# A change to a kernel

A Trainium2 kernel in Tile for eight cores. Each change is traced through the code before it is run; then its result is given, and at the end why.

## The inputs

From the reference program:

~~~python
D_MODEL = 2048
BATCH = 1
SEQ = 256
DEPTH = 1
HEAD_DIM = 128
N_HEADS_A = 8
N_HEADS_B = 8
MIX_WIDTH = (N_HEADS_A + N_HEADS_B) * HEAD_DIM
KV_RANK = 256
IDX_HEADS = 16
IDX_DIM = 64
TOPK_MAX = 256
N_BUCKETS = 32
MAX_DISTANCE = 128
D_FF = 5632
CONV_WIDTH = 3
Q_BLOCK = 128
EPS = 1e-6
COL_SIZES = (
    N_HEADS_A * HEAD_DIM,
    KV_RANK,
    IDX_HEADS * IDX_DIM,
    IDX_DIM,
    IDX_HEADS,
    N_HEADS_B * HEAD_DIM,
    N_HEADS_B * HEAD_DIM,
    N_HEADS_B * HEAD_DIM,
    N_HEADS_B,
)
D_IN = sum(COL_SIZES)
kernel_name = 'hymba_dsa_fox_convffn_layer'
_drawn_inputs = setup_float32
def setup_float32(seed: int = 0) -> dict:
    key = jax.random.key(0)
    ks = jax.random.split(key, 15)
    f32 = jnp.float32
    n = lambda k, s: jax.random.normal(k, s, f32)
    return {
        'x': n(ks[0], (BATCH, SEQ, D_MODEL)),
        'w_in': n(ks[1], (DEPTH, D_MODEL, D_IN)) * D_MODEL ** -0.5,
        'kv_norm_g': 1.0 + 0.02 * n(ks[2], (DEPTH, KV_RANK)),
        'w_uk': n(ks[3], (DEPTH, N_HEADS_A, HEAD_DIM, KV_RANK)) * KV_RANK ** -0.5,
        'w_uv': n(ks[4], (DEPTH, N_HEADS_A, KV_RANK, HEAD_DIM)) * KV_RANK ** -0.5,
        't5_table': 0.5 * n(ks[5], (N_BUCKETS, N_HEADS_A)),
        'fgate_b': 3.0 + 0.1 * n(ks[6], (DEPTH, N_HEADS_B)),
        'w_o': n(ks[7], (DEPTH, MIX_WIDTH, D_MODEL)) * MIX_WIDTH ** -0.5,
        'norm1_g': 1.0 + 0.02 * n(ks[8], (DEPTH, D_MODEL)),
        'norm2_g': 1.0 + 0.02 * n(ks[9], (DEPTH, D_MODEL)),
        'w_up': n(ks[10], (DEPTH, D_MODEL, 2 * D_FF)) * D_MODEL ** -0.5,
        'conv_w': 0.5 * n(ks[11], (DEPTH, CONV_WIDTH, 2 * D_FF)),
        'conv_b': 0.02 * n(ks[12], (DEPTH, 2 * D_FF)),
        'w_down': n(ks[13], (DEPTH, D_FF, D_MODEL)) * D_FF ** -0.5,
        'final_g': 1.0 + 0.02 * n(ks[14], (D_MODEL,)),
    }
def setup_float32(seed=0):
    import zlib
    import numpy as np
    out = dict(_drawn_inputs(seed))
    spreads = {}
    factors = {'kv_norm_g': 8.0, 'fgate_b': 35.696, 'norm2_g': 4.828, 'conv_b': 4.455, 'final_g': 7.749}
    for name, (base, spread) in spreads.items():
        noise = np.random.default_rng([zlib.crc32(name.encode()), seed]).standard_normal(out[name].shape)
        drawn = base * np.exp(spread * noise) if base else spread * noise
        out[name] = __import__('jax').numpy.asarray(drawn.astype(out[name].dtype))
    for name, factor in factors.items():
        out[name] = (out[name] * factor).astype(out[name].dtype)
    return out
def setup_inputs():
    return {k: jnp.asarray(v).astype(jnp.bfloat16) for k, v in setup_float32(0).items()}
~~~

## The kernel

This version passes the check below. Parts that the changes do not touch are left out, as marked.

~~~python
import math
import ml_dtypes
import numpy as np
from concourse import mybir
import concourse.bass as bass
ALL = ("core_a", "core_b", "hbm")
bf = mybir.dt.bfloat16
f16 = mybir.dt.float16
f32 = mybir.dt.float32
A = mybir.AluOpType
F = mybir.ActivationFunctionType
AX = mybir.AxisListType
NEG = -1e30
def input_shard_spec():
    return {
        "w_o": (None, None, ALL),
        "w_down": (None, None, ALL),
        "w_uk": (None, ALL, None, None),
        "fgate_b": (None, ALL),
        "norm2_g": (None, ALL),
        "final_g": (ALL,),
    }
def _buckets():
    n = np.arange(256)
    nf = np.maximum(n, 1).astype(np.float32)
    large = 16 + (np.log(nf / np.float32(16)) / np.float32(math.log(8.0)) * np.float32(16)).astype(np.int32)
    return np.where(n < 16, n, np.minimum(large, 31))
def _consts():
    p = np.arange(128)
    ident = np.eye(128, dtype=np.float32)
# ... lines 31 to 35 left out
    onehot = np.zeros((128, 512), np.float32)
# ... lines 37 to 39 left out
        onehot[b[max(d, 0)], j] = 1.0
# ... lines 41 to 65 left out
def kernel(tc, ins, outs):
# ... lines 67 to 76 left out
    d_bias = nc.dram_tensor("t5scratch", [8, 512], bf)
    pid = nc.sync.partition_id()
    E = mybir.EngineType
# ... lines 80 to 85 left out
    ):
        def psum(shape, dt=f32):
            return PS.tile(shape, dt, name="ps", tag="ps")
        def plong(shape):
            return PL.tile(shape, f32, name="pl", tag="pl")
        shared = {}
        def land(name, shape, dt):
            shared[name] = P.tile(shape, dt, name=name)
            return shared[name]
        rI = land("rI", [128, 8, 32], f32)
        rQ = land("rQ", [128, 8, 64], f16)
        rK = land("rK", [128, 8, 20], f32)
        rV = land("rV", [128, 8, 64], f16)
# ... lines 99 to 107 left out
def _body(nc, tc, ins, out, cc, pid, P, V, W, psum, plong, d_c1, d_rev, d_tri, d_c2, d_c3, d_cm, d_sel, d_bias, rI, rQ, rK, rV, rA, rB, rX, rS, rH, rY):
    paced = []
    def wdma(out, in_, window=4, after=None):
        i = nc.sync.dma_start(out=out, in_=in_)
        paced.append(i.ins.name)
        if len(paced) > window:
            tc.add_manual_dep(i.ins, paced[-1 - window], mybir.DependencyInfo(mybir.DependencyClass.Sync, mybir.DependencyReason.DATA),
                              reason="bounded weight prefetch")
        if after is not None:
            tc.add_manual_dep(i.ins, after.ins.name, mybir.DependencyInfo(mybir.DependencyClass.Sync, mybir.DependencyReason.DATA),
                              reason="leave the DMA engines to the exchange")
    sems = list(cc.sems)
    def gather(dst, src, dt=None):
        sem = sems.pop()
        d, i = (dst[:], src[:]) if dt is None else (dst[:].bitcast(dt), src[:].bitcast(dt))
        inc = cc.remote_dma_broadcast_einops(d, i, remote_sem=sem, repeat="R p f -> S p R f")
        cc.wait_inc(sem, inc, acquire=[dst[:]])
    def alltoall(dst, src):
        sem = sems.pop()
        inc = cc.remote_dma_broadcast_einops(dst[:], src[:], remote_sem=sem, rearrange="R p S f -> S p R f")
        cc.wait_inc(sem, inc, acquire=[dst[:]])
    mm = nc.tensor.matmul
    xb = V.tile([128, 2, 2048], bf, name="xb", offset=40960)
    xr = ins["x"][0].rearrange("(b p) d -> p b d", p=128)
    c1 = P.tile([128, 256], bf, name="c1")
    nc.scalar.dma_start(out=c1[:], in_=d_c1[:, :])
    g1r = P.tile([16, 128], bf, name="g1r")
    nc.scalar.dma_start(out=g1r[:], in_=ins["norm1_g"][0].rearrange("(k p) -> k p", p=128))
    nc.scalar.preload_act_table_set("natural_log_exp_and_others")
    t5 = P.tile([32, 8], bf, name="t5")
    c2 = P.tile([32, 640], bf, name="c2")
    rep2 = P.tile([64, 128], bf, name="rep2")
    c3 = P.tile([128, 96], bf, name="c3")
    selb = P.tile([128, 256], bf, name="selb")
    ident = c1[:, 0:128]
    diagm = c1[:, 128:256]
    rep = c2[:, 0:128]
    onehot = c2[:, 128:640]
    def load_x(q):
        nc.sync.dma_start(out=xb[:, :, q * 512:(q + 1) * 512], in_=xr[:, :, q * 512:(q + 1) * 512])
    wi = ins["w_in"][0].rearrange("(k p) c -> p k c", p=128)
# ... lines 149 to 152 left out
    w43 = P.tile([128, 16, 43], bf, name="w43")
    with nc.allow_non_contiguous_dma(reason="narrow column slices"):
        nc.sync.dma_start(out=w43[:, :, 32:42], in_=wi[:, :, bass.ds(pid * 10 + 2304, 10)])
    def wcol(name, base, off, dma, ks=(0, 4, 8, 12)):
        t = V.tile([128, 16, 128], bf, name=name, offset=off)
        def piece(k, **kw):
            dma(out=t[:, k:k + 4, :], in_=wi[:, k:k + 4, bass.ds(pid * 128 + base, 128)], **kw)
        for k in ks:
            piece(k)
        return t, piece
    waiq, iq_piece = wcol("waiq", 1280, 0, nc.sync.dma_start, (0, 4, 8))
    load_x(3)
    iq_piece(12)
    waq, _ = wcol("waq", 0, 4096, nc.sync.dma_start)
    cm = P.tile([32, 256], bf, name="cm")
    nc.sync.dma_start(out=cm[:], in_=d_cm[bass.ds(pid * 32, 32), :])
    eps = P.tile([128, 1], f32, name="eps")
    nc.vector.memset(eps[:], 1e-6)
    one = P.tile([128, 1], f32, name="one")
    nc.vector.memset(one[:], 1.0)
    ones = P.tile([128, 128], f32, name="ones")
    nc.vector.memset(ones[:], 1.0)
    onesb = P.tile([128, 1], bf, name="onesb")
    nc.vector.memset(onesb[:], 1.0)
    sy = [P.tile([128, 2], f32, name=f"sy{b}") for b in range(2)]
    ug = [P.tile([128, 258], f32, name=f"ug{i}") for i in range(2)]
    for i in range(2):
        nc.vector.memset(sy[i][:], 1.0)
        nc.vector.memset(ug[i][:, 0:2], 0.0)
    nc.gpsimd.dma_start(out=t5[:], in_=ins["t5_table"][:, :])
    nc.gpsimd.dma_start(out=c2[:], in_=d_c2[:, :])
    gpid = nc.gpsimd.partition_id()
    drop = P.tile([64, 256], bf, name="drop")
    nc.gpsimd.memset(drop[:], 0.0)
    identf = P.tile([128, 128], f32, name="identf")
    nc.gpsimd.tensor_copy(identf[:], ident)
    identh = P.tile([128, 128], f16, name="identh")
    nc.gpsimd.tensor_copy(identh[:], ident)
    nc.gpsimd.dma_start(out=c3[:], in_=d_c3[:, :])
    nc.gpsimd.dma_start(out=selb[:], in_=d_sel[bass.ds(gpid * 128, 128), :])
    swp = P.tile([64, 64], f32, name="swp")
    for h in range(2):
        nc.gpsimd.tensor_copy(swp[:, h * 32:(h + 1) * 32], identf[0:64, 32 - h * 32:64 - h * 32])
    self_ = P.tile([128, 2, 128], f32, name="self")
    c3f = P.tile([128, 96], f32, name="c3f")
    nc.gpsimd.tensor_copy(self_[:].rearrange("p a b -> p (a b)"), selb[:])
    nc.gpsimd.tensor_copy(c3f[:], c3[:])
    for h in range(2):
        nc.gpsimd.dma_start(out=rep2[h * 32:(h + 1) * 32, :], in_=d_c2[:, 0:128])
    cwr = P.tile([8, 704], bf, name="cwr")
    for g in range(2):
        nc.gpsimd.dma_start(out=cwr[g * 4:g * 4 + 3, :], in_=ins["conv_w"][0][:, bass.ds(gpid * 704 + g * 5632, 704)])
        nc.gpsimd.dma_start(out=cwr[g * 4 + 3:g * 4 + 4, :], in_=ins["conv_b"][:, bass.ds(gpid * 704 + g * 5632, 704)])
    gfb = P.tile([128, 256], bf, name="gfb")
    nc.gpsimd.dma_start(out=gfb[:], in_=ins["final_g"][:].partition_broadcast(128))
    kvgb = P.tile([128, 2], bf, name="kvgb")
    with nc.allow_non_contiguous_dma(reason="narrow slices"):
        nc.gpsimd.dma_start(out=kvgb[:], in_=ins["kv_norm_g"][0].rearrange("(p b) -> p b", b=2))
    fgb = P.tile([128, 1], bf, name="fgb")
    nc.gpsimd.dma_start(out=fgb[:], in_=ins["fgate_b"][0].partition_broadcast(128))
    rev = P.tile([128, 128], bf, name="rev")
    nc.gpsimd.dma_start(out=rev[:], in_=d_rev[:, :])
    g2r = P.tile([2, 128], bf, name="g2r")
    nc.gpsimd.dma_start(out=g2r[:], in_=ins["norm2_g"][0].rearrange("(k p) -> k p", p=128))
    pg = psum([128, 16], bf)
    nc.tensor.transpose(pg[:], g1r[:], ident[0:16, 0:16])
    g1 = P.tile([128, 16], f32, name="g1")
    nc.vector.tensor_copy(g1[:], pg[:])
    xh = V.tile([128, 16, 256], bf, name="xh", offset=20480)
    xT = V.tile([128, 16, 256], bf, name="xT", offset=28672)
    pk = plong([128, 2, 20])
    pi = plong([128, 256])
    wupC = [P.tile([128, 16, 256], bf, name=f"wupC{g}") for g in range(2)]
    wis = wupC[0][:].rearrange("p k (s c) -> p k s c", s=2)
    w20 = P.tile([128, 16, 2, 10], bf, name="w20")
    ss8 = P.tile([128, 2, 4], f32, name="ss8")
    wupA1 = P.tile([128, 16, 256], bf, name="wupA1")
    junk = wupA1[:].rearrange("p (b q k) c -> p b q (k c)", b=2, q=4)
    def square(b, q, vec=False):
        xq = xb[:, b, q * 512:(q + 1) * 512]
        if vec:
            nc.vector.scalar_tensor_tensor(junk[:, b, q], xq, 1.0, xq, op0=A.mult, op1=A.mult, accum_out=ss8[:, b, q:q + 1])
        else:
            nc.scalar.activation(junk[:, b, q], xq, F.Square, accum_out=ss8[:, b, q:q + 1])
    pts = []
    def transpose_quad(q):
        pt = psum([128, 4, 256], bf)
        pts.append(pt)
        for k in range(4):
            for b in range(2):
                nc.tensor.transpose(pt[:, k, b * 128:(b + 1) * 128], xb[:, b, (q * 4 + k) * 128:(q * 4 + k + 1) * 128], ident)
    def scale_iq(j):
        ks = slice(j * 4, j * 4 + 4)
        wg = W.tile([128, 4, 128], f32, name="wg")
        nc.vector.tensor_tensor(wg[:], waiq[:, ks, :], g1[:, ks].unsqueeze(2).to_broadcast([128, 4, 128]), A.mult)
        nc.scalar.copy(wis[:, ks, 0, :], wg[:])
        nc.vector.tensor_tensor(wis[:, ks, 1, :], wg[:], wis[:, ks, 0, :], A.subtract)
    def idx_quad(q):
        for k in range(q * 4, q * 4 + 4):
            for b in range(2):
                mm(pk[:, b, :], lhsT=xT[:, k, b * 128:(b + 1) * 128], rhs=w20[:, k].rearrange("p s c -> p (s c)"), start=(k + b == 0), stop=(k == 15), skip_group_check=True)
    def iq_quad(q):
        for k in range(q * 4, q * 4 + 4):
            for s in range(2):
                mm(pi[:], lhsT=wis[:, k, s, :], rhs=xT[:, k, :], start=(k + s == 0), stop=(k == 15 and s == 1))
    def proj_part(ps, w, lo, hi):
        for k in range(lo, hi):
            mm(ps[:], lhsT=w[:, k, :], rhs=xh[:, k, :], start=(k == 0), stop=(k == 15))
    def keep_pe_warm(n, w, x):
        pz = psum([128, 512])
        for i in range(n):
            mm(pz[:, 0:x.shape[-1]], lhsT=w, rhs=x, start=True, stop=True)
    for q in range(3):
        transpose_quad(q)
    pv8 = psum([8, 512])
    mm(pv8[:], lhsT=t5[:], rhs=onehot, start=True, stop=True)
    wg2 = P.tile([128, 16, 10], f32, name="wg2")
    square(0, 0)
    nc.scalar.copy(xT[:, 0:4, :], pts[0][:])
    nc.vector.tensor_copy(xT[:, 4:8, :], pts[1][:])
    square(1, 0)
    nc.scalar.copy(xT[:, 8:12, :], pts[2][:])
    nc.vector.tensor_tensor(wg2[:], w43[:, :, 32:42], g1[:].unsqueeze(2).to_broadcast([128, 16, 10]), A.mult)
    nc.vector.tensor_copy(w20[:, :, 0, :], wg2[:])
    nc.vector.tensor_tensor(w20[:, :, 1, :], wg2[:], w20[:, :, 0, :], A.subtract)
    square(0, 1, True)
    scale_iq(0)
    square(1, 1)
    scale_iq(1)
    square(0, 2)
    scale_iq(2)
    square(1, 2)
    keep_pe_warm(3, ident, xb[:, 0, 0:512])
    for q in range(3):
        idx_quad(q)
    iq_quad(0)
    transpose_quad(3)
    iq_quad(1)
    nc.scalar.copy(xT[:, 12:14, :], pts[3][:, 0:2, :])
    nc.vector.tensor_copy(xT[:, 14:16, :], pts[3][:, 2:4, :])
    scale_iq(3)
    idx_quad(3)
    msgK = P.tile([128, 20], f32, name="msgK")
    nc.vector.reduce_sum(msgK[:].rearrange("p (b c) -> p b c", b=2), pk[:].rearrange("p b (s c) -> p b c s", s=2), axis=AX.X)
    gather(rK, msgK)
    iq_quad(2)
    iq_quad(3)
    square(0, 3)
    square(1, 3)
    for k in range(0, 16, 4):
        for j in range(2):
            nc.vector.tensor_scalar(xh[:, k + j, :], xT[:, k + j, :], g1[:, k + j:k + j + 1], None, A.mult)
        if k == 0:
            msgI = P.tile([128, 8, 32], f32, name="msgI")
            cI = nc.scalar.copy(msgI[:].rearrange("p s t -> p (s t)"), pi[:])
            alltoall(rI, msgI)
        for j in range(2, 4):
            nc.scalar.activation(xh[:, k + j, :], xT[:, k + j, :], F.Copy, scale=g1[:, k + j:k + j + 1])
        if k == 0:
            ss1 = P.tile([128, 2], f32, name="ss1")
            nc.vector.reduce_sum(ss1[:], ss8[:], axis=AX.X)
            rstd = P.tile([128, 2], f32, name="rstd")
            def rsqrt(dst, src, n, tag):
                t = W.tile([128, 2], f32, name=f"ln{tag}")
                nc.scalar.activation(t[:], src, F.Ln, scale=1.0 / n, bias=eps[:])
                nc.scalar.activation(dst, t[:], F.Exp, scale=-0.5)
            rsqrt(rstd[:], ss1[:], 2048, "1")
    v8 = P.tile([8, 512], bf, name="v8")
    nc.scalar.copy(v8[:], pv8[:])
    with nc.allow_non_contiguous_dma(reason="narrow slices"):
        wdma(out=w43[:, :, 0:32], in_=wi[:, :, bass.ds(pid * 32 + 1024, 32)], after=cI)
    wuk = P.tile([128, 256], bf, name="wuk")
    nc.sync.dma_start(out=wuk[:], in_=ins["w_uk"][0, 0])
    wbq, _ = wcol("wbq", 2384, 8192, wdma)
    nc.sync.dma_start(out=d_bias[:, :], in_=v8[:])
    wbk, _ = wcol("wbk", 3408, 12288, wdma)
    with nc.allow_non_contiguous_dma(reason="narrow slices"):
        wdma(out=w43[:, :, 42:43], in_=wi[:, :, bass.ds(pid + 5456, 1)])
    biasr = P.tile([128, 2, 256], bf, name="biasr")
    for h in range(4):
        nc.sync.dma_start(out=biasr[h * 32:h * 32 + 32, :, :], in_=_overlap(d_bias, h * 512 + 224 - pid * 32))
    wbv, _ = wcol("wbv", 4432, 16384, wdma)
    tri_ = P.tile([128, 512], bf, name="tri")
    nc.sync.dma_start(out=tri_[:], in_=d_tri[:, :])
    wuv = V.tile([128, 8, 2, 128], bf, name="wuv", offset=36864)
    for h in range(0, 8, 4):
        wdma(out=wuv[:, h:h + 4], in_=ins["w_uv"][0].rearrange("h (p b) d -> p h b d", b=2)[:, h:h + 4])
    xs = P.tile([128, 2, 256], bf, name="xs")
    nc.sync.dma_start(out=xs[:], in_=xr[:, :, bass.ds(pid * 256, 256)])
    pq = psum([128, 256])
    proj_part(pq, waq, 0, 8)
    tri = tri_[:].rearrange("p (c s) -> p c s", c=2)
    delta = c3f[:, 0:32]
    hsel = c3f[:, 32:96].rearrange("p (c h) -> p c h", c=4)
    kk = P.tile([128, 2, 80], f32, name="kk")
    rKv = rK[:].rearrange("p r (b c) -> p b r c", b=2)
    rVv = rV[:].rearrange("p r (b c) -> p b r c", b=2)
    for b in range(2):
        nc.vector.tensor_scalar(kk[:, b, :].rearrange("p (r c) -> p r c", r=8), rKv[:, b], rstd[:, b:b + 1], None, A.mult)
    kk2 = P.tile([128, 2, 2, 64], f32, name="kk2")
    nc.vector.tensor_copy(kk2[:, :, 0, :], kk[:, :, 0:64])
    nc.scalar.copy(kk2[:, :, 1, :], kk[:, :, 0:64])
    pkt = psum([128, 256])
    for b in range(2):
        nc.tensor.transpose(pkt[:, b * 128:(b + 1) * 128], kk2[:, b].rearrange("p u c -> p (u c)"), identf[:])
    kT = P.tile([128, 256], f32, name="kT")
    nc.scalar.copy(kT[:], pkt[:])
    pw = psum([128, 16])
    for b in range(2):
        mm(pw[:], lhsT=self_[:, b, :], rhs=kk[:, b, 64:80], start=(b == 0), stop=(b == 1))
    wsel = P.tile([128, 4, 16], f32, name="wsel")
    nc.vector.tensor_tensor(wsel[:], hsel, pw[:].unsqueeze(1).to_broadcast([128, 4, 16]), A.mult)
    wcl = P.tile([128, 4], f32, name="wcl")
    nc.vector.reduce_sum(wcl[:], wsel[:], axis=AX.X)
    dw = P.tile([128, 4, 32], f32, name="dw")
    nc.vector.tensor_tensor(dw[:], delta.unsqueeze(1).to_broadcast([128, 4, 32]), wcl[:].unsqueeze(2).to_broadcast([128, 4, 32]), A.mult)
    dg = P.tile([128, 2, 128], f32, name="dg")
    for b in range(2):
        nc.vector.tensor_scalar(dg[:, b, :], identf[:], rstd[:, b:b + 1], None, A.mult)
    proj_part(pq, waq, 8, 16)
    psc = plong([64, 128])
    for u in range(2):
        mm(psc[u * 32:(u + 1) * 32, :], lhsT=ident[0:32, 0:32], rhs=cm[:, u * 128:(u + 1) * 128], start=True, stop=False, skip_group_check=True)
    rl = P.tile([128, 4, 256], f32, name="rl")
    for c in range(4):
        hh, rg = c // 2, c % 2
        pd = psum([128, 256])
        mm(pd[:], lhsT=rI[hh * 64:(hh + 1) * 64, rg * 4:(rg + 1) * 4, :].rearrange("p r t -> p (r t)"),
           rhs=kT[hh * 64:(hh + 1) * 64, :], start=True, stop=True)
        if c % 2 == 0:
            nc.scalar.activation(rl[:, c, :], pd[:], F.Relu)
        else:
            nc.vector.tensor_scalar(rl[:, c, :], pd[:], 0.0, None, A.max)
    for c in range(4):
        for u in range(2):
            mm(psc[u * 32:(u + 1) * 32, :], lhsT=dw[:, c, :], rhs=rl[:, c, u * 128:(u + 1) * 128], start=False, stop=(c == 3), skip_group_check=True)
    pb = psum([128, 2, 128])
    for b in range(2):
        mm(pb[:, b, :], lhsT=ones[:], rhs=dg[:, b, :], start=True, stop=True)
    rbc = P.tile([128, 256], f32, name="rbc")
    nc.scalar.copy(rbc[:], pb[:].rearrange("p a b -> p (a b)"))
    qar = W.tile([128, 256], f32, name="t")
    nc.scalar.mul(qar[:], pq[:], 128.0 ** -0.5)
    qa = P.tile([128, 256], f16, name="qa")
    nc.gpsimd.tensor_tensor(qa[:], qar[:], rbc[:], A.mult)
    kvg = P.tile([128, 2], f32, name="kvg")
    nc.gpsimd.tensor_copy(kvg[:], kvgb[:])
    fgf = P.tile([128, 1], f32, name="fgf")
    nc.gpsimd.tensor_copy(fgf[:], fgb[:])
    wk = [P.tile([64, 128], f32, name=f"wk{i}") for i in range(2)]
    top = P.tile([64, 64], f32, name="top")
    cur = psc
    def topk_round(r):
        nonlocal cur
        m8 = top[:, r * 8:(r + 1) * 8]
        nc.vector.max(m8, cur[:])
        if r < 7:
            nc.vector.match_replace(wk[r % 2][:], m8, cur[:], -3e38)
            cur = wk[r % 2]
    pkv = psum([128, 2, 32])
    for b in range(2):
        for k in range(16):
            mm(pkv[:, b, :], lhsT=xh[:, k, b * 128:(b + 1) * 128], rhs=w43[:, k, 0:32], start=(k == 0), stop=(k == 15), skip_group_check=True)
    msgV = P.tile([128, 64], f16, name="msgV")
    for b in range(2):
        nc.scalar.activation(msgV[:, b * 32:(b + 1) * 32], pkv[:, b, :], F.Copy, scale=rstd[:, b:b + 1])
    gather(rV, msgV)
    pbq = psum([128, 256])
    proj_part(pbq, wbq, 0, 16)
    wukv = wuk[:].rearrange("p (r b) -> p b r", b=2)
    msgQ = P.tile([128, 8, 64], f16, name="msgQ")
    msgQv = msgQ[:].rearrange("p s (b t) -> p b s t", b=2)
    for rb in range(2):
        pl = psum([128, 256])
        mm(pl[:], lhsT=wukv[:, rb, :], rhs=qa[:], start=True, stop=True)
        nc.scalar.activation(msgQv[:, rb], pl[:].rearrange("p (s t) -> p s t", s=8), F.Copy, scale=kvg[:, rb:rb + 1])
    alltoall(rQ, msgQ)
    pbk = psum([128, 256])
    proj_part(pbk, wbk, 0, 16)
    ssk = P.tile([128, 2], f32, name="ssk")
    for b in range(2):
        jk = W.tile([128, 256], f32, name="t3")
        nc.scalar.activation(jk[:].rearrange("p (r c) -> p r c", r=8), rVv[:, b], F.Square, accum_out=ssk[:, b:b + 1])
    rsk = P.tile([128, 2], f32, name="rsk")
    rsqrt(rsk[:], ssk[:], 256, "k")
    fqr = W.tile([128, 256], f32, name="t")
    nc.scalar.mul(fqr[:], pbq[:], 128.0 ** -0.5)
    fq = P.tile([128, 256], f16, name="fq")
    nc.gpsimd.tensor_tensor(fq[:], fqr[:], rbc[:], A.mult)
    fkr = W.tile([128, 256], f32, name="t")
    nc.scalar.copy(fkr[:], pbk[:])
    fk = P.tile([128, 256], f16, name="fk")
    nc.gpsimd.tensor_tensor(fk[:], fkr[:], rbc[:], A.mult)
    crow = P.tile([128, 2, 256], f16, name="crow")
    for b in range(2):
        nc.scalar.activation(crow[:, b, :].rearrange("p (r c) -> p r c", r=8), rVv[:, b], F.Copy, scale=rsk[:, b:b + 1])
    crv = crow[:].rearrange("p b (r i) -> p b i r", i=2)
    pf = psum([128, 2])
    for b in range(2):
        for k in range(16):
            mm(pf[:, b:b + 1], lhsT=xh[:, k, b * 128:(b + 1) * 128], rhs=w43[:, k, 42:43], start=(k + b == 0), stop=(k == 15), skip_group_check=True)
    for r in range(4):
        topk_round(r)
    z = P.tile([128, 2], f32, name="z")
    for b in range(2):
        nc.vector.scalar_tensor_tensor(z[:, b:b + 1], pf[:, b:b + 1], rstd[:, b:b + 1], fgf[:], op0=A.mult, op1=A.add)
    az = P.tile([128, 2], f32, name="az")
    nc.vector.scalar_tensor_tensor(az[:], z[:], -1.0, z[:], op0=A.mult, op1=A.max)
    mz = P.tile([128, 2], f32, name="mz")
    nc.vector.tensor_scalar(mz[:], z[:], 0.0, None, A.min)
    topk_round(4)
    topk_round(5)
    pct = psum([128, 2, 256], f16)
    for rb in range(2):
        for b in range(2):
            nc.tensor.transpose(pct[:, rb, b * 128:(b + 1) * 128], crv[:, b, rb, :], identh[:])
    cT = P.tile([128, 2, 256], f16, name="cT")
    nc.scalar.copy(cT[:], pct[:])
    rQc = P.tile([128, 2, 256], f16, name="rQc")
    nc.gpsimd.tensor_copy(rQc[:].rearrange("p b (s t) -> p b s t", s=8), rQ[:].rearrange("p s (b t) -> p b s t", b=2))
    ez = P.tile([128, 2], f32, name="ez")
    nc.scalar.activation(ez[:], az[:], F.Exp, scale=-1.0)
    lz = P.tile([128, 2], f32, name="lz")
    nc.scalar.activation(lz[:], ez[:], F.Ln, bias=one[:])
    nlf = P.tile([128, 2], f32, name="nlf")
    nc.gpsimd.tensor_tensor(nlf[:], lz[:], mz[:], A.subtract)
    nlh = P.tile([128, 2], bf, name="nlh")
    nc.gpsimd.tensor_copy(nlh[:], nlf[:])
    nll = P.tile([128, 2], bf, name="nll")
    nc.gpsimd.tensor_tensor(nll[:], nlf[:], nlh[:], A.subtract)
    fv = P.tile([128, 2, 128], f16, name="fv")
    pbv = psum([128, 2, 128])
    def fox_v(b):
        for k in range(16):
            mm(pbv[:, b, :], lhsT=xh[:, k, b * 128:(b + 1) * 128], rhs=wbv[:, k, :], start=(k == 0), stop=(k == 15))
    fox_v(0)
    pL = []
    for T in range(2):
        pl = plong([128, 256]) if T == 0 else psum([128, 256])
        pL.append(pl)
        for rb in range(2):
            mm(pl[:], lhsT=rQc[:, rb, T * 128:(T + 1) * 128], rhs=cT[:, rb, :], start=(rb == 0), stop=False)
        mm(pl[:], lhsT=rev, rhs=biasr[:, T, :], start=False, stop=False)
        mm(pl[:], lhsT=rep, rhs=cm[:], start=False, stop=False)
    pS = [psum([128, 256]) for _ in range(2)]
    def fox_logits(b):
        n = 128 * (b + 1)
        mm(pS[b][:, 0:n], lhsT=fq[:, b * 128:(b + 1) * 128], rhs=fk[:, 0:n], start=True, stop=False)
        mm(pS[b][:, b * 128:n], lhsT=ident, rhs=diagm, start=False, stop=False)
        for c in range(b + 1):
            for i, part in enumerate((nlh, nll)):
                mm(pS[b][:, 0:n], lhsT=part[:, c:c + 1].to_broadcast([128, 128]), rhs=tri[:, c, 0:n], start=False, stop=(c == b and i == 1))
    fox_logits(0)
    fox_logits(1)
    topk_round(6)
    topk_round(7)
    ptw = psum([64, 64])
    mm(ptw[:], lhsT=swp[:], rhs=top[:, ::-1], start=True, stop=True)
    mrg = P.tile([64, 64], f32, name="mrg")
    nc.vector.tensor_tensor(mrg[:], ptw[:], top[:], A.max)
    kth = P.tile([64, 1], f32, name="kth")
    nc.vector.tensor_reduce(kth[:], mrg[:], AX.X, A.min)
    for u in range(2):
        us = slice(u * 32, (u + 1) * 32)
        nc.vector.tensor_scalar(drop[us, u * 128:(u + 1) * 128], psc[us, :], kth[us, 0:1], NEG, A.is_lt, A.mult)
    for T in range(2):
        mm(pL[T][:], lhsT=rep2[:], rhs=drop[:], start=False, stop=True)
    fox_v(1)
    keep_pe_warm(3, ident, xh[:, 0, :])
    fnm = P.tile([128, 2], f32, name="fnm")
    fsm = P.tile([128, 2], f32, name="fsm")
    pe = []
    for b in range(2):
        n = 128 * (b + 1)
        nc.vector.tensor_reduce(fnm[:, b:b + 1], pS[b][:, 0:n], AX.X, A.max, negate=True)
        pe.append(W.tile([128, 256], f32, name="t2"))
        nc.scalar.activation(pe[b][:, 0:n], pS[b][:, 0:n], F.Exp, bias=fnm[:, b:b + 1], accum_out=fsm[:, b:b + 1])
    qT = P.tile([128, 2, 256], f16, name="qT")
    qnm = P.tile([128, 2], f32, name="qnm")
    qsm = P.tile([128, 2], f32, name="qsm")
    qe = P.tile([128, 2, 256], f16, name="qe")
    qp = P.tile([128, 2, 256], f16, name="qp")
    for T in range(2):
        nc.vector.tensor_reduce(qnm[:, T:T + 1], pL[T][:], AX.X, A.max, negate=True)
        nc.scalar.activation(qe[:, T, :], pL[T][:], F.Exp, bias=qnm[:, T:T + 1], accum_out=qsm[:, T:T + 1])
    nc.vector.reciprocal(fsm[:], fsm[:])
    prs = []
    for b in range(2):
        n = 128 * (b + 1)
        prs.append(W.tile([128, 256], f16, name="pr"))
# ... lines 543 to 552 left out
    pT = P.tile([128, 2, 256], f16, name="pT")
# ... lines 554 to 559 left out
    olT = P.tile([128, 2, 256], f16, name="olT")
# ... lines 561 to 576 left out
    msgA = P.tile([128, 256], f16, name="msgA")
    nc.vector.tensor_copy(msgA[:], pA[:].rearrange("p h t -> p (h t)"))
    gather(rA, msgA)
    msgB = P.tile([128, 256], f16, name="msgB")
    cB = nc.scalar.copy(msgB[:], po[:])
    gather(rB, msgB)
    wo = V.tile([128, 16, 256], bf, name="wo", offset=28672)
    for k in range(0, 16, 4):
        wdma(out=wo[:, k:k + 4, :], in_=ins["w_o"][0].rearrange("(k p) c -> p k c", p=128)[:, k:k + 4, :])
    wupA = [V.tile([128, 16, 256], bf, name="wupA0", offset=40960), wupA1]
    wupD = [P.tile([128, 16, 192], bf, name=f"wupD{g}") for g in range(2)]
# ... lines 588 to 591 left out
    def load_wup(t, g, c0, cn, **kw):
        for k in range(0, 16, 4):
            wdma(out=t[g][:, k:k + 4, :], in_=wu[:, k:k + 4, bass.ds(pid * 704 + 5632 * g + c0, cn)], **kw)
            kw.pop("after", None)
    load_wup(wupC, 0, 256, 256, window=3)
    load_wup(wupC, 1, 256, 256, window=3)
    pgg = psum([128, 2], bf)
    nc.tensor.transpose(pgg[:], g2r[:], ident[0:2, 0:2])
    g2 = P.tile([128, 2], f32, name="g2")
# ... lines 601 to 609 left out
    cwd = P.tile([8, 2, 64], bf, name="cwd")
# ... lines 611 to 613 left out
    cw = P.tile([128, 7, 8], f32, name="cw")
# ... lines 615 to 622 left out
    msgX = [P.tile([128, 256], bf, name=f"msgX{i}") for i in range(2)]
    sq = P.tile([128, 2, 256], bf, name="sq")
# ... lines 625 to 636 left out
    msgS = P.tile([128, 2], f32, name="msgS")
# ... lines 638 to 640 left out
        load_wup(wupD, g, 512, 192, window=4)
    wdn = V.tile([128, 8, 5, 256], bf, name="wdn", offset=0)
    wdh = V.tile([64, 8, 256], bf, name="wdh", offset=20480)
# ... lines 644 to 647 left out
    wdma(out=wdh[:], in_=wd[640:704, :, :])
    x1h = [P.tile([128, 256], bf, name=f"x1h{cb}") for cb in range(2)]
    x1l = [P.tile([128, 256], bf, name=f"x1l{cb}") for cb in range(2)]
# ... lines 651 to 653 left out
    rbc2 = P.tile([128, 256], f32, name="rbc2")
    def conv(parts):
        ts = []
        for ps, sc, u in parts:
            nc.vector.tensor_tensor(u[:, 2:258], ps, rbc2[:], A.mult)
            t = W.tile([128, 256], f32, name="t")
            nc.scalar.activation(t[:], u[:, 2:258], F.Identity, scale=sc[:, 2:3], bias=sc[:, 3:4])
            ts.append(t)
        for i, (ps, sc, u) in enumerate(parts):
            t2 = W.tile([128, 256], f32, name="t2")
            nc.vector.scalar_tensor_tensor(t2[:], u[:, 1:257], sc[:, 1:2], ts[i][:], op0=A.mult, op1=A.add)
            ts[i] = t2
        for i, (ps, sc, u) in enumerate(parts):
            t3 = W.tile([128, 256], f32, name="t3")
# ... lines 668 to 670 left out
    msgH = [P.tile([128 if m < 5 else 64, 256], bf, name=f"msgH{m}") for m in range(6)]
    wmx = V.tile([128, 16, 2, 64], bf, name="wmx", offset=24576)
    def up_mm(m):
        if m < 5:
            pu = [psum([128, 256]) for _ in range(2)]
            ws = [lambda k, g=g: (wupA, wupC, wupD)[m // 2][g][:, k, m % 2 * 128:m % 2 * 128 + 128] for g in range(2)]
        else:
            pu = [psum([128, 256])]
            ws = [lambda k: wmx[:, k].rearrange("p u c -> p (u c)")]
        return pu, ws
    def up_half(pu, ws, cb):
        for g, w in enumerate(ws):
            for r in range(8):
                mm(pu[g][:], lhsT=w(r * 2 + cb), rhs=rX[cb][:, r, :], start=(r + cb == 0), stop=(r == 7 and cb == 1))
    def up_tail(m, pu):
        if m < 5:
            tg, tv = conv([(pu[0][:], cw[:, m, 0:4], ug[0]), (pu[1][:], cw[:, m, 4:8], ug[1])])
            sg = W.tile([128, 256], f32, name="sg")
            nc.scalar.activation(sg[:], tg[:], F.Silu)
            nc.vector.tensor_tensor(msgH[m][:], sg[:], tv[:], A.mult)
        else:
            (tm,) = conv([(pu[0][:], cw[:, 6, 0:4], ug[0])])
            sg = W.tile([128, 256], f32, name="sg")
            nc.scalar.activation(sg[0:64, :], tm[0:64, :], F.Silu)
            vv = W.tile([64, 256], f32, name="vv", bufs=1)
# ... lines 696 to 703 left out
    s2 = P.tile([128, 2], f32, name="s2")
    nc.vector.reduce_sum(s2[:], rS[:].rearrange("p r b -> p b r"), axis=AX.X)
    rstd2 = P.tile([128, 2], f32, name="rstd2")
# ... lines 707 to 726 left out
    py = [[plong([128, 128]), psum([128, 128])] for _ in range(2)]
# ... lines 728 to 732 left out
    msgY = [P.tile([128, 260], bf, name=f"msgY{i}") for i in range(2)]
    def send_y(b):
        jy = W.tile([128, 256], bf, name="jy")
        for cb in range(2):
            o = 1 - cb
            nc.scalar.activation(jy[:, cb * 128:(cb + 1) * 128], py[b][cb][:], F.Square, accum_out=msgY[b][:, 256 + 2 * cb:258 + 2 * cb].bitcast(f32))
            nc.vector.tensor_tensor(msgY[b][:, o * 128:(o + 1) * 128], py[b][o][:], gfb[:, o * 128:(o + 1) * 128], A.mult)
        gather(rY[b], msgY[b], mybir.dt.int16)
# ... lines 741 to 749 left out
    for b in range(2):
        nc.vector.reduce_sum(sy[b][:, 0:1], rY[b][:, :, 256:260].bitcast(f32), axis=AX.XY)
        ry = P.tile([128, 2], f32, name=f"ry{b}")
        rsqrt(ry[:], sy[b][:], 2048, "y")
        ob = V.tile([128, 8, 256], bf, name=f"ob{b}", offset=28672 + 4096 * b)
# ... lines 755 to 761 left out
def _overlap(d, off):
    base = d[:, :].flatten()[bass.ds(off, 2335)]
    return bass.AP(tensor=base.tensor, offset=base.offset, ap=[[1, 32], [2048, 2], [1, 256]], runtime_checks=base.runtime_checks)
~~~

## The check

Each version is built for the chip and then run in the instruction-level simulator with its race detector on. The run must end, and the outputs must be finite and agree with the reference within bounds. A version can fail by a data race, a semaphore race, a deadlock, NaN or inf, wrong values, a read of memory that it has not written, or a refusal by the build. The simulator fills memory that was never written with NaN and refuses most reads of bytes that still belong to an earlier tile. Tile gives a tile its slot at its first write; tiles of one tag take their slots in the order in which the code first writes them, while other ready work may be reordered; a deadlock over slots is found when the kernel is built. The race detector takes semaphore waits and drains, with what follows from them, as order. Queue order serves between TensorE's matmuls and transposes, except in the row-tile case below; on another engine it does not order a compute instruction's write after an earlier compute instruction's read, whatever the distance. It also counts as data races, when nothing orders them, two engines on one PSUM bank and 32-partition quadrant, reads included; two matmuls from different row tiles of one tiling mode into one bank and quadrant; and two Pool instructions in which different Q7 cores both read or both write the same 16 partitions, the cores being counted from each operand's start partition. A wait on an engine's compute instruction covers its earlier compute instructions. Most reads of SBUF or PSUM bytes last written under another tensor's name are refused, padding included.

## Change 1, to the kernel above

~~~diff
--- before.py
+++ after.py
@@ -197,6 +197,101 @@
     c3f = P.tile([128, 96], f32, name="c3f")
     nc.gpsimd.tensor_copy(self_[:].rearrange("p a b -> p (a b)"), selb[:])
     nc.gpsimd.tensor_copy(c3f[:], c3[:])
+    pg = psum([128, 16], bf)
+    nc.tensor.transpose(pg[:], g1r[:], ident[0:16, 0:16])
+    g1 = P.tile([128, 16], f32, name="g1")
+    nc.vector.tensor_copy(g1[:], pg[:])
+    xh = V.tile([128, 16, 256], bf, name="xh", offset=20480)
+    xT = V.tile([128, 16, 256], bf, name="xT", offset=28672)
+    pk = plong([128, 2, 20])
+    pi = plong([128, 256])
+    wupC = [P.tile([128, 16, 256], bf, name=f"wupC{g}") for g in range(2)]
+    wis = wupC[0][:].rearrange("p k (s c) -> p k s c", s=2)
+    w20 = P.tile([128, 16, 2, 10], bf, name="w20")
+    wupA1 = P.tile([128, 16, 256], bf, name="wupA1")
+    pts = []
+    def transpose_quad(q):
+        pt = psum([128, 4, 256], bf)
+        pts.append(pt)
+        for k in range(4):
+            for b in range(2):
+                nc.tensor.transpose(pt[:, k, b * 128:(b + 1) * 128], xb[:, b, (q * 4 + k) * 128:(q * 4 + k + 1) * 128], ident)
+    def scale_iq(j):
+        for k in range(j * 4, j * 4 + 4):
+            nc.scalar.activation(wis[:, k, 0, :], waiq[:, k, :], F.Copy, scale=g1[:, k:k + 1])
+            nc.vector.scalar_tensor_tensor(wis[:, k, 1, :], waiq[:, k, :], g1[:, k:k + 1], wis[:, k, 0, :], op0=A.mult, op1=A.subtract)
+    def idx_quad(q):
+        for k in range(q * 4, q * 4 + 4):
+            for b in range(2):
+                mm(pk[:, b, :], lhsT=xT[:, k, b * 128:(b + 1) * 128], rhs=w20[:, k].rearrange("p s c -> p (s c)"), start=(k + b == 0), stop=(k == 15), skip_group_check=True)
+    def gram_quad(q):
+        for k in range(q * 4, q * 4 + 4):
+            for b in range(2):
+                xk = xT[:, k, b * 128:(b + 1) * 128]
+                mm(pgr[:, b, :], lhsT=xk, rhs=xk, start=(k + b == 0), stop=(k == 15), skip_group_check=True)
+    def iq_quad(q):
+        for s in range(2):
+            for k in range(q * 4, q * 4 + 4):
+                mm(pi[:], lhsT=wis[:, k, s, :], rhs=xT[:, k, :], start=(k + s == 0), stop=(k == 15 and s == 1))
+    def proj_part(ps, w, lo, hi):
+        for k in range(lo, hi):
+            mm(ps[:], lhsT=w[:, k, :], rhs=xh[:, k, :], start=(k == 0), stop=(k == 15))
+    def keep_pe_warm(n, w, x):
+        pz = psum([128, 512])
+        for i in range(n):
+            mm(pz[:, 0:x.shape[-1]], lhsT=w, rhs=x, start=True, stop=True)
+    def scale_x(lo, hi):
+        for k in range(lo, hi):
+            nc.vector.tensor_scalar(xh[:, k, :], xT[:, k, :], g1[:, k:k + 1], None, A.mult)
+    pv8 = psum([8, 512])
+    for q in range(3):
+        transpose_quad(q)
+    mm(pv8[:], lhsT=t5[:], rhs=onehot, start=True, stop=True)
+    pgr = psum([128, 2, 128])
+    nc.vector.tensor_copy(xT[:, 0:4, :], pts[0][:])
+    nc.vector.tensor_copy(xT[:, 4:8, :], pts[1][:])
+    nc.scalar.copy(xT[:, 8:12, :], pts[2][:])
+    v8 = P.tile([8, 512], bf, name="v8")
+    nc.scalar.copy(v8[:], pv8[:])
+    wg2 = P.tile([128, 16, 10], f32, name="wg2")
+    nc.vector.tensor_tensor(wg2[:], w43[:, :, 32:42], g1[:].unsqueeze(2).to_broadcast([128, 16, 10]), A.mult)
+    nc.vector.tensor_copy(w20[:, :, 0, :], wg2[:])
+    nc.vector.tensor_tensor(w20[:, :, 1, :], wg2[:], w20[:, :, 0, :], A.subtract)
+    for q in range(3):
+        gram_quad(q)
+        idx_quad(q)
+    scale_iq(0)
+    scale_iq(1)
+    transpose_quad(3)
+    iq_quad(0)
+    scale_iq(2)
+    scale_x(0, 2)
+    nc.scalar.copy(xT[:, 12:14, :], pts[3][:, 0:2, :])
+    nc.vector.tensor_copy(xT[:, 14:16, :], pts[3][:, 2:4, :])
+    iq_quad(1)
+    gram_quad(3)
+    idx_quad(3)
+    msgK = P.tile([128, 20], f32, name="msgK")
+    nc.vector.reduce_sum(msgK[:].rearrange("p (b c) -> p b c", b=2), pk[:].rearrange("p b (s c) -> p b c s", s=2), axis=AX.X)
+    gather(rK, msgK)
+    ss1 = P.tile([128, 2], f32, name="ss1")
+    for b in range(2):
+        jd = W.tile([128, 128], f32, name="jd")
+        nc.vector.scalar_tensor_tensor(jd[:], pgr[:, b, :], 1.0, identf[:], op0=A.mult, op1=A.mult, accum_out=ss1[:, b:b + 1])
+    scale_x(2, 4)
+    iq_quad(2)
+    scale_iq(3)
+    iq_quad(3)
+    rstd = P.tile([128, 2], f32, name="rstd")
+    def rsqrt(dst, src, n, tag):
+        t = W.tile([128, 2], f32, name=f"ln{tag}")
+        nc.scalar.activation(t[:], src, F.Ln, scale=1.0 / n, bias=eps[:])
+        nc.scalar.activation(dst, t[:], F.Exp, scale=-0.5)
+    rsqrt(rstd[:], ss1[:], 2048, "1")
+    scale_x(4, 8)
+    msgI = P.tile([128, 8, 32], f32, name="msgI")
+    cI = nc.scalar.copy(msgI[:].rearrange("p s t -> p (s t)"), pi[:])
+    alltoall(rI, msgI)
     for h in range(2):
         nc.gpsimd.dma_start(out=rep2[h * 32:(h + 1) * 32, :], in_=d_c2[:, 0:128])
     cwr = P.tile([8, 704], bf, name="cwr")
@@ -214,113 +309,8 @@
     nc.gpsimd.dma_start(out=rev[:], in_=d_rev[:, :])
     g2r = P.tile([2, 128], bf, name="g2r")
     nc.gpsimd.dma_start(out=g2r[:], in_=ins["norm2_g"][0].rearrange("(k p) -> k p", p=128))
-    pg = psum([128, 16], bf)
-    nc.tensor.transpose(pg[:], g1r[:], ident[0:16, 0:16])
-    g1 = P.tile([128, 16], f32, name="g1")
-    nc.vector.tensor_copy(g1[:], pg[:])
-    xh = V.tile([128, 16, 256], bf, name="xh", offset=20480)
-    xT = V.tile([128, 16, 256], bf, name="xT", offset=28672)
-    pk = plong([128, 2, 20])
-    pi = plong([128, 256])
-    wupC = [P.tile([128, 16, 256], bf, name=f"wupC{g}") for g in range(2)]
-    wis = wupC[0][:].rearrange("p k (s c) -> p k s c", s=2)
-    w20 = P.tile([128, 16, 2, 10], bf, name="w20")
-    ss8 = P.tile([128, 2, 4], f32, name="ss8")
-    wupA1 = P.tile([128, 16, 256], bf, name="wupA1")
-    junk = wupA1[:].rearrange("p (b q k) c -> p b q (k c)", b=2, q=4)
-    def square(b, q, vec=False):
-        xq = xb[:, b, q * 512:(q + 1) * 512]
-        if vec:
-            nc.vector.scalar_tensor_tensor(junk[:, b, q], xq, 1.0, xq, op0=A.mult, op1=A.mult, accum_out=ss8[:, b, q:q + 1])
-        else:
-            nc.scalar.activation(junk[:, b, q], xq, F.Square, accum_out=ss8[:, b, q:q + 1])
-    pts = []
-    def transpose_quad(q):
-        pt = psum([128, 4, 256], bf)
-        pts.append(pt)
-        for k in range(4):
-            for b in range(2):
-                nc.tensor.transpose(pt[:, k, b * 128:(b + 1) * 128], xb[:, b, (q * 4 + k) * 128:(q * 4 + k + 1) * 128], ident)
-    def scale_iq(j):
-        ks = slice(j * 4, j * 4 + 4)
-        wg = W.tile([128, 4, 128], f32, name="wg")
-        nc.vector.tensor_tensor(wg[:], waiq[:, ks, :], g1[:, ks].unsqueeze(2).to_broadcast([128, 4, 128]), A.mult)
-        nc.scalar.copy(wis[:, ks, 0, :], wg[:])
-        nc.vector.tensor_tensor(wis[:, ks, 1, :], wg[:], wis[:, ks, 0, :], A.subtract)
-    def idx_quad(q):
-        for k in range(q * 4, q * 4 + 4):
-            for b in range(2):
-                mm(pk[:, b, :], lhsT=xT[:, k, b * 128:(b + 1) * 128], rhs=w20[:, k].rearrange("p s c -> p (s c)"), start=(k + b == 0), stop=(k == 15), skip_group_check=True)
-    def iq_quad(q):
-        for k in range(q * 4, q * 4 + 4):
-            for s in range(2):
-                mm(pi[:], lhsT=wis[:, k, s, :], rhs=xT[:, k, :], start=(k + s == 0), stop=(k == 15 and s == 1))
-    def proj_part(ps, w, lo, hi):
-        for k in range(lo, hi):
-            mm(ps[:], lhsT=w[:, k, :], rhs=xh[:, k, :], start=(k == 0), stop=(k == 15))
-    def keep_pe_warm(n, w, x):
-        pz = psum([128, 512])
-        for i in range(n):
-            mm(pz[:, 0:x.shape[-1]], lhsT=w, rhs=x, start=True, stop=True)
-    for q in range(3):
-        transpose_quad(q)
-    pv8 = psum([8, 512])
-    mm(pv8[:], lhsT=t5[:], rhs=onehot, start=True, stop=True)
-    wg2 = P.tile([128, 16, 10], f32, name="wg2")
-    square(0, 0)
-    nc.scalar.copy(xT[:, 0:4, :], pts[0][:])
-    nc.vector.tensor_copy(xT[:, 4:8, :], pts[1][:])
-    square(1, 0)
-    nc.scalar.copy(xT[:, 8:12, :], pts[2][:])
-    nc.vector.tensor_tensor(wg2[:], w43[:, :, 32:42], g1[:].unsqueeze(2).to_broadcast([128, 16, 10]), A.mult)
-    nc.vector.tensor_copy(w20[:, :, 0, :], wg2[:])
-    nc.vector.tensor_tensor(w20[:, :, 1, :], wg2[:], w20[:, :, 0, :], A.subtract)
-    square(0, 1, True)
-    scale_iq(0)
-    square(1, 1)
-    scale_iq(1)
-    square(0, 2)
-    scale_iq(2)
-    square(1, 2)
-    keep_pe_warm(3, ident, xb[:, 0, 0:512])
-    for q in range(3):
-        idx_quad(q)
-    iq_quad(0)
-    transpose_quad(3)
-    iq_quad(1)
-    nc.scalar.copy(xT[:, 12:14, :], pts[3][:, 0:2, :])
-    nc.vector.tensor_copy(xT[:, 14:16, :], pts[3][:, 2:4, :])
-    scale_iq(3)
-    idx_quad(3)
-    msgK = P.tile([128, 20], f32, name="msgK")
-    nc.vector.reduce_sum(msgK[:].rearrange("p (b c) -> p b c", b=2), pk[:].rearrange("p b (s c) -> p b c s", s=2), axis=AX.X)
-    gather(rK, msgK)
-    iq_quad(2)
-    iq_quad(3)
-    square(0, 3)
-    square(1, 3)
-    for k in range(0, 16, 4):
-        for j in range(2):
-            nc.vector.tensor_scalar(xh[:, k + j, :], xT[:, k + j, :], g1[:, k + j:k + j + 1], None, A.mult)
-        if k == 0:
-            msgI = P.tile([128, 8, 32], f32, name="msgI")
-            cI = nc.scalar.copy(msgI[:].rearrange("p s t -> p (s t)"), pi[:])
-            alltoall(rI, msgI)
-        for j in range(2, 4):
-            nc.scalar.activation(xh[:, k + j, :], xT[:, k + j, :], F.Copy, scale=g1[:, k + j:k + j + 1])
-        if k == 0:
-            ss1 = P.tile([128, 2], f32, name="ss1")
-            nc.vector.reduce_sum(ss1[:], ss8[:], axis=AX.X)
-            rstd = P.tile([128, 2], f32, name="rstd")
-            def rsqrt(dst, src, n, tag):
-                t = W.tile([128, 2], f32, name=f"ln{tag}")
-                nc.scalar.activation(t[:], src, F.Ln, scale=1.0 / n, bias=eps[:])
-                nc.scalar.activation(dst, t[:], F.Exp, scale=-0.5)
-            rsqrt(rstd[:], ss1[:], 2048, "1")
-    v8 = P.tile([8, 512], bf, name="v8")
-    nc.scalar.copy(v8[:], pv8[:])
     with nc.allow_non_contiguous_dma(reason="narrow slices"):
-        wdma(out=w43[:, :, 0:32], in_=wi[:, :, bass.ds(pid * 32 + 1024, 32)], after=cI)
+        wdma(out=w43[:, :, 0:32], in_=wi[:, :, bass.ds(pid * 32 + 1024, 32)], window=2)
     wuk = P.tile([128, 256], bf, name="wuk")
     nc.sync.dma_start(out=wuk[:], in_=ins["w_uk"][0, 0])
     wbq, _ = wcol("wbq", 2384, 8192, wdma)
@@ -340,36 +330,38 @@
     xs = P.tile([128, 2, 256], bf, name="xs")
     nc.sync.dma_start(out=xs[:], in_=xr[:, :, bass.ds(pid * 256, 256)])
     pq = psum([128, 256])
-    proj_part(pq, waq, 0, 8)
     tri = tri_[:].rearrange("p (c s) -> p c s", c=2)
     delta = c3f[:, 0:32]
     hsel = c3f[:, 32:96].rearrange("p (c h) -> p c h", c=4)
+    proj_part(pq, waq, 0, 6)
+    dg = P.tile([128, 2, 128], f32, name="dg")
+    for b in range(2):
+        nc.vector.tensor_scalar(dg[:, b, :], identf[:], rstd[:, b:b + 1], None, A.mult)
     kk = P.tile([128, 2, 80], f32, name="kk")
-    rKv = rK[:].rearrange("p r (b c) -> p b r c", b=2)
+    nc.vector.tensor_copy(kk[:].rearrange("p b (r c) -> p b r c", r=8), rK[:].rearrange("p r (b c) -> p b r c", b=2))
     rVv = rV[:].rearrange("p r (b c) -> p b r c", b=2)
-    for b in range(2):
-        nc.vector.tensor_scalar(kk[:, b, :].rearrange("p (r c) -> p r c", r=8), rKv[:, b], rstd[:, b:b + 1], None, A.mult)
-    kk2 = P.tile([128, 2, 2, 64], f32, name="kk2")
-    nc.vector.tensor_copy(kk2[:, :, 0, :], kk[:, :, 0:64])
-    nc.scalar.copy(kk2[:, :, 1, :], kk[:, :, 0:64])
+    pw = psum([128, 16])
+    for b in range(2):
+        mm(pw[:], lhsT=self_[:, b, :], rhs=kk[:, b, 64:80], start=(b == 0), stop=(b == 1))
     pkt = psum([128, 256])
     for b in range(2):
-        nc.tensor.transpose(pkt[:, b * 128:(b + 1) * 128], kk2[:, b].rearrange("p u c -> p (u c)"), identf[:])
+        for u in range(2):
+            mm(pkt[u * 64:(u + 1) * 64, b * 128:(b + 1) * 128], lhsT=kk[:, b, 0:64], rhs=dg[:, b, :], start=True, stop=True)
     kT = P.tile([128, 256], f32, name="kT")
     nc.scalar.copy(kT[:], pkt[:])
-    pw = psum([128, 16])
-    for b in range(2):
-        mm(pw[:], lhsT=self_[:, b, :], rhs=kk[:, b, 64:80], start=(b == 0), stop=(b == 1))
+    pb = psum([128, 2, 128])
+    for b in range(2):
+        mm(pb[:, b, :], lhsT=ones[:], rhs=dg[:, b, :], start=True, stop=True)
+    rbc = P.tile([128, 256], f32, name="rbc")
+    nc.scalar.copy(rbc[:], pb[:].rearrange("p a b -> p (a b)"))
     wsel = P.tile([128, 4, 16], f32, name="wsel")
     nc.vector.tensor_tensor(wsel[:], hsel, pw[:].unsqueeze(1).to_broadcast([128, 4, 16]), A.mult)
     wcl = P.tile([128, 4], f32, name="wcl")
     nc.vector.reduce_sum(wcl[:], wsel[:], axis=AX.X)
     dw = P.tile([128, 4, 32], f32, name="dw")
     nc.vector.tensor_tensor(dw[:], delta.unsqueeze(1).to_broadcast([128, 4, 32]), wcl[:].unsqueeze(2).to_broadcast([128, 4, 32]), A.mult)
-    dg = P.tile([128, 2, 128], f32, name="dg")
-    for b in range(2):
-        nc.vector.tensor_scalar(dg[:, b, :], identf[:], rstd[:, b:b + 1], None, A.mult)
-    proj_part(pq, waq, 8, 16)
+    scale_x(8, 16)
+    proj_part(pq, waq, 6, 12)
     psc = plong([64, 128])
     for u in range(2):
         mm(psc[u * 32:(u + 1) * 32, :], lhsT=ident[0:32, 0:32], rhs=cm[:, u * 128:(u + 1) * 128], start=True, stop=False, skip_group_check=True)
@@ -383,22 +375,19 @@
             nc.scalar.activation(rl[:, c, :], pd[:], F.Relu)
         else:
             nc.vector.tensor_scalar(rl[:, c, :], pd[:], 0.0, None, A.max)
+    proj_part(pq, waq, 12, 14)
     for c in range(4):
         for u in range(2):
             mm(psc[u * 32:(u + 1) * 32, :], lhsT=dw[:, c, :], rhs=rl[:, c, u * 128:(u + 1) * 128], start=False, stop=(c == 3), skip_group_check=True)
-    pb = psum([128, 2, 128])
-    for b in range(2):
-        mm(pb[:, b, :], lhsT=ones[:], rhs=dg[:, b, :], start=True, stop=True)
-    rbc = P.tile([128, 256], f32, name="rbc")
-    nc.scalar.copy(rbc[:], pb[:].rearrange("p a b -> p (a b)"))
+    proj_part(pq, waq, 14, 16)
+    kvg = P.tile([128, 2], f32, name="kvg")
+    nc.gpsimd.tensor_copy(kvg[:], kvgb[:])
+    fgf = P.tile([128, 1], f32, name="fgf")
+    nc.gpsimd.tensor_copy(fgf[:], fgb[:])
     qar = W.tile([128, 256], f32, name="t")
     nc.scalar.mul(qar[:], pq[:], 128.0 ** -0.5)
     qa = P.tile([128, 256], f16, name="qa")
     nc.gpsimd.tensor_tensor(qa[:], qar[:], rbc[:], A.mult)
-    kvg = P.tile([128, 2], f32, name="kvg")
-    nc.gpsimd.tensor_copy(kvg[:], kvgb[:])
-    fgf = P.tile([128, 1], f32, name="fgf")
-    nc.gpsimd.tensor_copy(fgf[:], fgb[:])
     wk = [P.tile([64, 128], f32, name=f"wk{i}") for i in range(2)]
     top = P.tile([64, 64], f32, name="top")
     cur = psc
@@ -414,11 +403,6 @@
         for k in range(16):
             mm(pkv[:, b, :], lhsT=xh[:, k, b * 128:(b + 1) * 128], rhs=w43[:, k, 0:32], start=(k == 0), stop=(k == 15), skip_group_check=True)
     msgV = P.tile([128, 64], f16, name="msgV")
-    for b in range(2):
-        nc.scalar.activation(msgV[:, b * 32:(b + 1) * 32], pkv[:, b, :], F.Copy, scale=rstd[:, b:b + 1])
-    gather(rV, msgV)
-    pbq = psum([128, 256])
-    proj_part(pbq, wbq, 0, 16)
     wukv = wuk[:].rearrange("p (r b) -> p b r", b=2)
     msgQ = P.tile([128, 8, 64], f16, name="msgQ")
     msgQv = msgQ[:].rearrange("p s (b t) -> p b s t", b=2)
@@ -427,6 +411,11 @@
         mm(pl[:], lhsT=wukv[:, rb, :], rhs=qa[:], start=True, stop=True)
         nc.scalar.activation(msgQv[:, rb], pl[:].rearrange("p (s t) -> p s t", s=8), F.Copy, scale=kvg[:, rb:rb + 1])
     alltoall(rQ, msgQ)
+    for b in range(2):
+        nc.scalar.activation(msgV[:, b * 32:(b + 1) * 32], pkv[:, b, :], F.Copy, scale=rstd[:, b:b + 1])
+    gather(rV, msgV)
+    pbq = psum([128, 256])
+    proj_part(pbq, wbq, 0, 16)
     pbk = psum([128, 256])
     proj_part(pbk, wbk, 0, 16)
     ssk = P.tile([128, 2], f32, name="ssk")
@@ -451,17 +440,15 @@
     for b in range(2):
         for k in range(16):
             mm(pf[:, b:b + 1], lhsT=xh[:, k, b * 128:(b + 1) * 128], rhs=w43[:, k, 42:43], start=(k + b == 0), stop=(k == 15), skip_group_check=True)
-    for r in range(4):
+    for r in range(8):
         topk_round(r)
     z = P.tile([128, 2], f32, name="z")
     for b in range(2):
-        nc.vector.scalar_tensor_tensor(z[:, b:b + 1], pf[:, b:b + 1], rstd[:, b:b + 1], fgf[:], op0=A.mult, op1=A.add)
+        nc.scalar.activation(z[:, b:b + 1], pf[:, b:b + 1], F.Identity, scale=rstd[:, b:b + 1], bias=fgf[:])
     az = P.tile([128, 2], f32, name="az")
-    nc.vector.scalar_tensor_tensor(az[:], z[:], -1.0, z[:], op0=A.mult, op1=A.max)
+    nc.scalar.activation(az[:], z[:], F.Abs)
     mz = P.tile([128, 2], f32, name="mz")
-    nc.vector.tensor_scalar(mz[:], z[:], 0.0, None, A.min)
-    topk_round(4)
-    topk_round(5)
+    nc.scalar.activation(mz[:], z[:], F.Relu, scale=-1.0)
     pct = psum([128, 2, 256], f16)
     for rb in range(2):
         for b in range(2):
@@ -475,7 +462,7 @@
     lz = P.tile([128, 2], f32, name="lz")
     nc.scalar.activation(lz[:], ez[:], F.Ln, bias=one[:])
     nlf = P.tile([128, 2], f32, name="nlf")
-    nc.gpsimd.tensor_tensor(nlf[:], lz[:], mz[:], A.subtract)
+    nc.gpsimd.tensor_tensor(nlf[:], lz[:], mz[:], A.add)
     nlh = P.tile([128, 2], bf, name="nlh")
     nc.gpsimd.tensor_copy(nlh[:], nlf[:])
     nll = P.tile([128, 2], bf, name="nll")
@@ -504,8 +491,6 @@
                 mm(pS[b][:, 0:n], lhsT=part[:, c:c + 1].to_broadcast([128, 128]), rhs=tri[:, c, 0:n], start=False, stop=(c == b and i == 1))
     fox_logits(0)
     fox_logits(1)
-    topk_round(6)
-    topk_round(7)
     ptw = psum([64, 64])
     mm(ptw[:], lhsT=swp[:], rhs=top[:, ::-1], start=True, stop=True)
     mrg = P.tile([64, 64], f32, name="mrg")
~~~

### Trace

1. The hunks, in order.
   - Hunk 1 moves the front section above the `rep2`, `cwr`, `gfb`, `kvgb`, `fgb`, `rev` and `g2r` loads. It drops `ss8`, `junk` and `square`, and adds `gram_quad` with the PSUM tile `pgr` and the W tag `jd`. It rewrites `scale_iq` without `wg`, swaps the loops of `iq_quad`, and splits the `xh` scaling into `scale_x`.
   - Hunk 2 deletes the old front section. The `w43[:, :, 0:32]` load loses `after=cI` and gets `window=2`.
   - Hunk 3 moves `dg` and `pb`/`rbc` up, makes `kk` an unscaled copy, drops `kk2`, builds `pkt` by matmul, and splits `pq` 0-6, 6-12, 12-14, 14-16.
   - Hunk 4 moves `kvg`/`fgf` before `qar`.
   - Hunks 5 and 6 send `rQ` before `rV` and move `pbq` after both.
   - Hunks 7 to 9 run eight top-k rounds together, move `z`, `az` and `mz` to ScalarE, and turn `nlf` into an add.

2. `gram_quad` and zero regions. `start=(k + b == 0)` is true once, at k=0, b=0, and clears the bits of the whole `pgr` bank. At k=0, b=1 columns 128-255 have clear bits, so they are overwritten; k=1 onwards adds. Does the interleaved `idx_quad` clear anything there? Its start at k=0, b=0 goes to `pk`, a tile of another pool, hence another bank. The Trainium skill's PSUM page allows exactly this: one `first_mm` per bank, with later groups on disjoint columns. At k=15 both halves are complete.

3. The sum of squares. `pgr[p, b, j]` is the sum over d of x[p]·x[j] within block b. Multiplying by `identf` and summing along the row gives x[p]·x[p] over 16·128 = 2048 entries. `xT` is the unscaled transpose (`pts` copied from `xb`), so `g1` does not enter. The VectorE instruction takes one PSUM input and one SBUF input, which is legal, and `accum_out` sums the product as the removed vector `square` did. `identf` was written by the Pool copy above. `ss1` then feeds `rsqrt(..., 2048, "1")`, the same quantity as before.

4. `iq_quad` with s outside. At q=0, s=0, k=0 start is true; s=1, k=0 gives 1, hence false, and accumulates. For q=2, k runs 8..11 for s=0 and then s=1, with no start. At q=3, s=1, k=15 stop is true and is the last matmul. The sum over (k, s) is complete.

5. `scale_iq`. ScalarE writes `wis[:, k, 0]` = bf16(waiq·g1); VectorE writes waiq·g1 − `wis[:, k, 0]`, the low part. The arithmetic is fp32 inside, as it was through `wg`. Quads 0 and 1 are written before `iq_quad(0)` and `iq_quad(1)`, quad 2 before `iq_quad(2)`, quad 3 before `iq_quad(3)`. No k is read before it is written.

6. `scale_x` against its readers. Writes occur at 0-1, 2-3, 4-7, then 8-15. `proj_part(pq, waq, 0, 6)` reads k 0..5, already written by `scale_x(4, 8)`. `proj_part(pq, waq, 6, 12)` follows `scale_x(8, 16)`. Parts 12-14 and 14-16 end with stop at k=15, before `qar`. `pkv`, `pbq` and `pf` come after all of them. `xT` is now read later, but `wo`, the next printed tile at offset 28672, is loaded only after the `msgA` and `msgB` gathers, far down the code.

7. `pkt` by matmul. `mm(pkt[u * 64:(u + 1) * 64, b * 128:(b + 1) * 128], lhsT=kk[:, b, 0:64], rhs=dg[:, b, :], start=True, stop=True)` has K=128, M=64, N=128. Could the start at b=1 spoil b=0? It clears bits and leaves data, and nothing accumulates later in `pkt`. Outputs at partitions 0 and 64 are column tiles; all four matmuls use the full row span, so no two row tiles meet in the bank. Element [u·64+c, b·128+t] = kk[t, b, c]·rstd[t, b], the old `kT` exactly duplicated over u.

8. `kk` is unscaled, so `pw` loses rstd. Does that alter the selection? `pw` picks the index weights of the query token; the missing factor is a positive rstd per query. `psc` holds mask plus the sum of w·relu(q·k), and each row belongs to one query, which has one row per half of the keys. `rI` was already without the query's rstd. A positive factor per query keeps the order over keys, and `kth`, which merges the query's two rows, and the `A.is_lt` test see the same factor. Keys still carry rstd through `dg`. The contents of `cm` come from `_consts`, partly left out. A large negative mask survives a row factor near 1, since x is standard normal. The set of dropped keys is therefore the same apart from near-ties.

9. The forget gate. `z` = rstd·pf + fgf by Identity, with pointer scale and bias; ScalarE may read PSUM. `az` = |z|. `mz` = relu(−z) = −min(z, 0). `lz + mz` equals the old `lz − min(z, 0)`. Relu and abs are fillers in every table set by the skill's ScalarE page, and Identity is used in `conv`. The Pool add is [128, 2] on SBUF, starting at partition 0 in all operands.

10. PSUM slots. In first-write order: pg, pt0, pt1, pt2, pv8, pgr, pt3, pq, pw, pkt, pb, pd0-3, pkv, pl, pl, pbq. The number of buffers is in left-out lines of `kernel`. Tiles that stay live across others include `pgr` (over pt3) and `pq` (over pw to pd3). Could pt3 wait for `pgr`? pg, pt0, pt1, pt2 and pv8 are released by copies that need no later tile. During `pq`, the tiles pw, pkt, pb and the pds are each emptied by ScalarE or VectorE from operands already available. Slots come from a free pool rather than a fixed rotation, so a pd does not have to wait for `pq`. `pkv` waits over the two `pl` tiles; `qa`, which they need, depends on `pq` and `rbc` only. Later `pbv`, `pL[1]` and both `pS` are all live at once, more than is pinned here. No cycle appears.

11. Exchanges. Each call pops its own semaphore, and the popping order is the same on all cores: rK, rI, rQ, rV. `rQ` sent before `rV` changes both assignments on every core alike. Does any send wait on a later peer send? `msgK` needs `pk`; `msgI` needs `pi`; `msgQ` needs `qa`, `wuk` and `kvg`; `msgV` needs `pkv` and `rstd`. `msgQ` needs `rbc`, hence `dg` and `rstd`, all local. Of the Pool loads now behind the first exchanges, `kvgb` and `fgb` feed only `kvg` and `fgf`, used after rI. Even if waits held the Pool queue, each core's send of an exchange precedes its own wait.

12. The lost `after=cI`. It was pacing. The load writes columns 0:32 of `w43`, while `wg2` reads columns 32:42, which are other bytes; `pkv` reads 0:32 later under Tile's tracked dependency. No earlier `wdma` call is printed, so `window=2` adds no edge for this load. `cI` is still defined.

13. Names and space. `rKv`, `kk2`, `ss8`, `junk` and `wg` have no printed use left. W trades 2 KiB per `wg` buffer for 512 B per `jd` buffer and P shrinks. `pgr` is bound before `gram_quad` is first called. `v8` is written before the `d_bias` store. `top` gets all eight rounds in order, with the same `cur` alternation, before `ptw`.

14. Weighing. The riskiest new access is the `pkt` matmul at partitions 64-127 with repeated starts; its closing line is `start=True, stop=True`, as nothing accumulates there. Next is the unscaled `kk`, closed by the row-wise threshold on `psc`. What remains is near-tie selection and the unseen buffer count. The forecast is a pass.

Verdict before the run: it passes the check (chance of passing: 83 in 100).

### Result

The version passed the check.

## Why change 1 passed

A near version was refused by the build:

~~~text
AssertionError: matmul: the stationary operand (lhsT) lowers to [[160, 128], [0, 2], [1, 64]], which must be a [K, M] pattern with exactly one free dimension (got 3 dims including the partition dim); slice or rearrange lhsT so its free dims merge (the compiler back end: "RHS AP can only have one free dimension")
~~~

From that version to this one:

~~~diff
--- before.py
+++ after.py
@@ -346,5 +346,6 @@
     pkt = psum([128, 256])
     for b in range(2):
-        mm(pkt[:, b * 128:(b + 1) * 128], lhsT=kk[:, b, 0:64].unsqueeze(1).to_broadcast([128, 2, 64]), rhs=dg[:, b, :], start=True, stop=True)
+        for u in range(2):
+            mm(pkt[u * 64:(u + 1) * 64, b * 128:(b + 1) * 128], lhsT=kk[:, b, 0:64], rhs=dg[:, b, :], start=True, stop=True)
     kT = P.tile([128, 256], f32, name="kT")
     nc.scalar.copy(kT[:], pkt[:])
~~~

The place that could break most easily is the new `pkt` product. It replaces `kk2` and two transposes and must put the 64 columns of `kk` on partitions 0-63 and again on 64-127, because the `pd` matmuls slice `kT[hh * 64:(hh + 1) * 64, :]`.

The line that keeps it right is the added `for u in range(2):` with `pkt[u * 64:(u + 1) * 64, b * 128:(b + 1) * 128]` and `lhsT=kk[:, b, 0:64]`. The duplication is done by output partition, so the stationary operand stays a plain `[K, M]` pattern: 128 partitions and one free dimension of 64.

The near version duplicated inside the operand with `kk[:, b, 0:64].unsqueeze(1).to_broadcast([128, 2, 64])`. Its message gives that pattern: `[[160, 128], [0, 2], [1, 64]]`. The step-0 dimension cannot merge with the step-1 one, so two free dimensions remain and the build refuses. The rule, one free dimension for `lhsT`, comes from the message.

The four matmuls have `start=True, stop=True` on disjoint pieces of one bank. The Trainium skill's PSUM page says a start clears bits, not data, so finished pieces survive. All four contract over 128 partitions, so different row tiles do not meet there.

On a chip. No chip run of this version is shown, and a pass in the simulator leaves that open.

The trace in hindsight. The forecast was right. Step 7 decided it: it checked the output pieces, the repeated starts and the row tiles of the `pkt` matmul, and worked out the duplicated `kT`. It did not test the free dimensions of `lhsT`, the rule the near version broke.

The order of first writes in step 10 agrees with the code: `pgr` is first written in `gram_quad` after `pv8`, and the two `pl` tiles of rQ are followed by `pbq`. Step 1 is false in one detail: it puts the whole split of `pq` in hunk 3, but the parts 12-14 and 14-16 stand in hunk 4. Nothing in the forecast rests on that.

The result settles the doubts over PSUM slots in step 10 and near-ties in step 8 for this run. Step 10 rested on the left-out buffer count, and step 8 on the left-out contents of `cm`.

To carry over. When a transpose of a duplicated operand is replaced by a matmul, count the free dimensions of `lhsT` after merging. A step-0 broadcast beside a 64-wide run leaves two, whereas writing two output partition ranges leaves one.
